# A change to a kernel

A Trainium2 kernel in Tile. Each change is traced through the code before it is run; then its result is given, and at the end why.

## The inputs

From the reference program:

~~~python
D_MODEL = 1024
BATCH = 1
SEQ = 512
DEPTH = 2
CHUNK = 64
Q_BLOCK = 128
NORM_EPS = 1e-6
N_MIXERS = 2
N_GDN_LAYERS = (DEPTH + 1) // 2
N_MLA_LAYERS = DEPTH // 2
GDN_K_HEADS = D_MODEL // 128
GDN_V_HEADS = 2 * GDN_K_HEADS
GDN_HEAD_K = 128
GDN_HEAD_V = 128
GDN_CONV = 4
GDN_KEY_DIM = GDN_K_HEADS * GDN_HEAD_K
GDN_VAL_DIM = GDN_V_HEADS * GDN_HEAD_V
GDN_CONV_DIM = 2 * GDN_KEY_DIM + GDN_VAL_DIM
GDN_IN_DIM = GDN_CONV_DIM + GDN_VAL_DIM + 2 * GDN_V_HEADS
MLA_HEADS = D_MODEL // 128
MLA_Q_RANK = 3 * D_MODEL // 8
MLA_KV_RANK = D_MODEL // 4
MLA_NOPE = 128
MLA_ROPE = 64
MLA_V = 128
MLA_IN_DIM = MLA_Q_RANK + MLA_KV_RANK + MLA_ROPE
ROPE_BASE = 10000.0
D_FF = -(-8 * D_MODEL // (3 * 256)) * 256
kernel_name = "hybrid_gdn_mla_chunk_causal_trunk"
_drawn_inputs = setup_inputs
def setup_inputs(seed: int = 0) -> dict:
    key = jax.random.key(seed)
    ks = jax.random.split(key, 24)
    f32 = jnp.float32
    def dense(k, shape, fan_in):
        return jax.random.normal(k, shape, f32) * fan_in ** -0.5
    def gain(k, shape):
        return 1.0 + 0.02 * jax.random.normal(k, shape, f32)
    x = jax.random.normal(ks[0], (BATCH, SEQ, D_MODEL), f32)
    offsets = jax.random.randint(ks[1], (BATCH, 1), 0, 128) * CHUNK
    positions = (offsets + jnp.arange(SEQ, dtype=jnp.int32)[None, :]).astype(jnp.int32)
    dt = jnp.exp(jax.random.uniform(ks[7], (N_GDN_LAYERS, GDN_V_HEADS), f32,
                                    math.log(1e-3), math.log(1e-1)))
    return {
        "x": x,
        "positions": positions,
        "norm_mix": gain(ks[2], (DEPTH, D_MODEL)),
        "norm_ffn": gain(ks[3], (DEPTH, D_MODEL)),
        "gdn_w_in": dense(ks[4], (N_GDN_LAYERS, D_MODEL, GDN_IN_DIM), D_MODEL),
        "gdn_conv_w": dense(ks[5], (N_GDN_LAYERS, GDN_CONV, GDN_CONV_DIM), GDN_CONV),
        "gdn_a_log": jnp.log(jax.random.uniform(ks[6], (N_GDN_LAYERS, GDN_V_HEADS), f32, 1.0, 16.0)),
        "gdn_dt_bias": dt + jnp.log(-jnp.expm1(-dt)),
        "gdn_out_norm": gain(ks[8], (N_GDN_LAYERS, GDN_HEAD_V)),
        "gdn_w_out": dense(ks[9], (N_GDN_LAYERS, GDN_VAL_DIM, D_MODEL), GDN_VAL_DIM),
        "mla_w_in": dense(ks[10], (N_MLA_LAYERS, D_MODEL, MLA_IN_DIM), D_MODEL),
        "mla_q_norm": gain(ks[11], (N_MLA_LAYERS, MLA_Q_RANK)),
        "mla_w_q_up": dense(ks[12], (N_MLA_LAYERS, MLA_Q_RANK, MLA_HEADS * (MLA_NOPE + MLA_ROPE)), MLA_Q_RANK),
        "mla_kv_norm": gain(ks[13], (N_MLA_LAYERS, MLA_KV_RANK)),
        "mla_w_kv_up": dense(ks[14], (N_MLA_LAYERS, MLA_KV_RANK, MLA_HEADS * (MLA_NOPE + MLA_V)), MLA_KV_RANK),
        "mla_w_out": dense(ks[15], (N_MLA_LAYERS, MLA_HEADS * MLA_V, D_MODEL), MLA_HEADS * MLA_V),
        "ffn_w_gate_up": dense(ks[16], (DEPTH, D_MODEL, 2 * D_FF), D_MODEL),
        "ffn_w_down": dense(ks[17], (DEPTH, D_FF, D_MODEL), D_FF),
        "final_norm": gain(ks[18], (D_MODEL,)),
    }
def setup_inputs(seed=0):
    import zlib
    import numpy as np
    out = dict(_drawn_inputs(seed))
    spreads = {}
    factors = {'norm_ffn': 3.139,
     'gdn_out_norm': 4.427,
     'mla_q_norm': 8.0,
     'mla_kv_norm': 8.0,
     'final_norm': 2.906}
    for name, (base, spread) in spreads.items():
        noise = np.random.default_rng([zlib.crc32(name.encode()), seed]).standard_normal(out[name].shape)
        drawn = base * np.exp(spread * noise) if base else spread * noise
        out[name] = __import__('jax').numpy.asarray(drawn.astype(out[name].dtype))
    for name, factor in factors.items():
        out[name] = (out[name] * factor).astype(out[name].dtype)
    return out
~~~

## The kernel

This version passes the check below. Parts that the changes do not touch are left out, as marked.

~~~python
import math
from contextlib import ExitStack
import numpy as np
import concourse.bass as bass
import concourse.tile as tile
from concourse import mybir
from concourse.masks import make_identity
from concourse._compat import with_exitstack
F32 = mybir.dt.float32
F32R = mybir.dt.float32r
I32 = mybir.dt.int32
AF = mybir.ActivationFunctionType
ALU = mybir.AluOpType
AX = mybir.AxisListType
P = 128
T = 512
D = 1024
KT = D // P
WST = 3
WK = 4
FRONT = (0, 1) * 8
EARLY = 6
SPARE = (2.2, 4.2)
DOWN = ((0, 8), (8, 7), (15, 7))
EPS = 1e-6
DFF = 2816
FT = DFF // P
CH = 64
NCH = T // CH
KH = 8
VH = 16
QR = 3
KVR = 2
RD = 64
PI_LO = 3.1415925
SCALE = 192.0 ** -0.5
def _view(t, off, dims):
    return bass.AP(tensor=t.tensor, offset=t.offset + off, ap=[t.ap[0]] + dims)
@with_exitstack
def tile_trunk(ctx, tc, x, positions, norm_mix, norm_ffn, gdn_w_in, gdn_conv_w, gdn_a_log,
# ... lines 41 to 46 left out
    cp = ctx.enter_context(tc.tile_pool(name="cp", bufs=1))
    wp = ctx.enter_context(tc.tile_pool(name="wp", bufs=2))
    bp = ctx.enter_context(tc.tile_pool(name="bp", bufs=1))
    sp = ctx.enter_context(tc.tile_pool(name="sp", bufs=2))
    pp = ctx.enter_context(tc.tile_pool(name="pp", bufs=2, space=bass.MemoryType.PSUM))
    dp = ctx.enter_context(tc.tile_pool(name="dp", bufs=1, space=bass.MemoryType.DRAM))
    T2_BUFS = 7
    PS_BUFS = {"mm": 2, "sm": 2, "aa": 2, "st": 2}
    def psum(tag, shape=(P, T)):
        return pp.tile(list(shape), F32, name="ps_" + tag, tag=tag, bufs=PS_BUFS[tag])
    def temp(shape, dtype=F32):
        return sp.tile(list(shape), dtype, name="temp", tag="t2", bufs=T2_BUFS)
    def slot(shape, tag, dtype=F32):
        return bp.tile(list(shape), dtype, name="slot_" + tag, tag=tag)
    ident = cp.tile([P, P], F32, name="ident")
    make_identity(nc, ident)
    ones = cp.tile([P, P], F32, name="ones")
    dve.memset(ones, 1.0)
    neghalf = cp.tile([P, 8], F32, name="neghalf")
    dve.memset(neghalf, -0.5)
    x_rows = slot([P, 4, D], "z0")
    mix_rows, gain_rows, conv_rows = temp([16, P]), temp([30, P]), temp([P, P])
    for t in range(4):
        sync.dma_start(x_rows[:, t], x[0, t * P:(t + 1) * P, :])
        if t == 1:
            sync.dma_start(mix_rows, norm_mix.rearrange("l (r p) -> (l r) p", p=P))
    ba_w = temp([P, KT, 32])
    sync.dma_start(ba_w, gdn_w_in[0][:, 6144:6176].rearrange("(k p) c -> p k c", p=P))
    gains = cp.tile([P, 46], F32, name="gains")
    convw = cp.tile([P, 4, 32], F32, name="convw")
    hcol = cp.tile([64, 2], F32, name="hcol")
    ps = psum("aa")
    pe.transpose(ps[:, 0:16], mix_rows, ident[:16, :16])
    dve.tensor_copy(gains[:, 0:16], ps[:, 0:16])
    def load_tables():
        sync.dma_start(conv_rows, gdn_conv_w[0].rearrange("k (t p) -> (k t) p", p=P))
        sync.dma_start(hcol[32:48, 0:1], gdn_a_log[0].rearrange("(h o) -> h o", o=1))
        sync.dma_start(hcol[32:48, 1:2], gdn_dt_bias[0].rearrange("(h o) -> h o", o=1))
        sync.dma_start(gain_rows[0:16, :], norm_ffn.rearrange("l (r p) -> (l r) p", p=P))
        for r0, n, src in ((16, 8, final_norm), (24, 3, mla_q_norm[0]), (27, 2, mla_kv_norm[0]),
                           (29, 1, gdn_out_norm[0])):
            sync.dma_start(gain_rows[r0:r0 + n, :], src.rearrange("(r p) -> r p", p=P))
    def turn_tables():
        ps = psum("aa")
        pe.transpose(ps[:, 0:P], conv_rows, ident)
        dve.tensor_copy(convw, ps[:, 0:P].rearrange("p (k t) -> p k t", k=4))
        ps = psum("aa")
        pe.transpose(ps[:, 0:30], gain_rows, ident[:30, :30])
        dve.tensor_copy(gains[:, 16:46], ps[:, 0:30])
    def gain(row):
        return gains[:, row:row + 1]
    def split(hi, lo, src):
        act.activation(hi, src, AF.Copy)
        return dve.tensor_tensor(lo, src, hi.bitcast(F32), op=ALU.subtract)
    def after(first, then):
        tc.add_manual_dep(then.ins, first.ins.name, mybir.DependencyInfo(
            mybir.DependencyClass.NoSync, mybir.DependencyReason.DATA))
    order, loaded, parted, room, last_split = [], [], [], [], [None]
    def load_next():
        src, nk = order.pop(0)
        st = wp.tile([P, KT, P], F32, name="wst", tag="wst", bufs=WST)
        sync.dma_start(st[:, :nk], src.rearrange("(k p) c -> p k c", p=P))
        loaded.append((st, nk))
    def split_next():
        st, nk = loaded.pop(0)
        pair = ([], [])
        for k0 in range(0, nk, WK):
            n = min(WK, nk - k0)
            if room:
                hi, lo = room.pop(0)
            else:
                hi = wp.tile([P, WK, P], F32R, name="whi", tag="whi", bufs=2 * KT // WK)
                lo = wp.tile([P, WK, P], F32R, name="wlo", tag="wlo", bufs=2 * KT // WK)
            last_split[0] = split(hi[:, :n], lo[:, :n], st[:, k0:k0 + n])
            for part, t in zip(pair, (hi, lo)):
                part.extend(t[:, i] for i in range(n))
        parted.append(pair)
    def weights():
        while order and len(loaded) + len(parted) < 3:
            load_next()
        while loaded and len(parted) < 2:
            split_next()
        return parted.pop(0)
    def columns(src, tiles):
        return [(src[:, t * P:(t + 1) * P], KT) for t in tiles]
    def ffn_units(layer):
        wg, wd = ffn_w_gate_up[layer], ffn_w_down[layer]
        return (columns(wg, [t for m in range(FT) for t in (m, FT + m)])
                + [(wd[k0 * P:(k0 + nk) * P, m * P:(m + 1) * P], nk)
                   for m in range(KT) for k0, nk in DOWN])
    def mm3(o, ah, al, bh, bl, start, stop):
        pe.matmul(o, lhsT=ah, rhs=bh, start=start, stop=False)
        pe.matmul(o, lhsT=ah, rhs=bl, start=False, stop=False)
        return pe.matmul(o, lhsT=al, rhs=bh, start=False, stop=stop)
    def dense(o, w, nk, rh, rl, k0=0, start=True, stop=True):
        for k in range(nk):
            last = mm3(o, w[0][k], w[1][k], rh[k0 + k], rl[k0 + k],
                       start and k == 0, stop and k == nk - 1)
        return last
    def rstd(ssq, n, scale):
        ms = sp.tile([P, 4], F32, name="ms", tag="ms")
        r = sp.tile([P, 4], F32, name="r", tag="rs", bufs=3)
        dve.tensor_scalar(ms[:, :n], ssq, scale, EPS, op0=ALU.mult, op1=ALU.add)
        pool.tensor_tensor(r[:, :n], ms[:, :n], neghalf[:, :n], op=ALU.pow)
        return r
    def token_sum(acc):
        ps = psum("aa")
        for t in range(4):
            pe.matmul(ps[:, t:t + 1], lhsT=acc[:, t * P:(t + 1) * P], rhs=ones[:, 0:1],
                      start=True, stop=True)
        return ps[:, 0:4]
    def spread(r):
        diag = temp([P, 4, P])
        dve.tensor_tensor(diag, ident.unsqueeze(1).broadcast_to([P, 4, P]),
                          r.unsqueeze(2).broadcast_to([P, 4, P]), op=ALU.mult)
        ps = psum("aa")
        pe.matmul(ps, lhsT=ones, rhs=diag.rearrange("p a b -> p (a b)"), start=True, stop=True)
        rb = sp.tile([P, T], F32, name="rb", tag="rb", bufs=2)
        act.activation(rb, ps, AF.Copy)
        return rb
    def add_square(acc, src, first):
        if first:
            act.activation(acc, src, AF.Square)
        else:
            sq = temp([P, T])
            act.activation(sq, src, AF.Square)
            dve.tensor_tensor(acc, acc, sq, op=ALU.add)
    def new_acc():
        return sp.tile([P, T], F32, name="acc", tag="acc", bufs=1)
    def new_h():
        pair = (bp.tile([P, KT, T], F32R, name="h_hi", tag="h_hi"),
                bp.tile([P, KT, T], F32R, name="h_lo", tag="h_lo"))
        return tuple([t[:, k] for k in range(KT)] for t in pair)
    def gained(h, kt, src, row):
        act.activation(h[0][kt], src, AF.Copy, scale=gain(row))
        return dve.scalar_tensor_tensor(h[1][kt], src, gain(row), h[0][kt].bitcast(F32),
                                        op0=ALU.mult, op1=ALU.subtract)
    h = new_h()
    banks = [psum(tag) for tag in ("mm", "sm", "st", "aa") for _ in range(2)]
    ssq = sp.tile([P, 2, 4], F32, name="ssq", tag="ssq")
# ... lines 187 to 208 left out
        last = gained(h, k, banks[k], k)
    gdn = ExitStack()
    gp = gdn.enter_context(tc.tile_pool(name="gp", bufs=2, reuse_waits="tile"))
    w_in = gdn_w_in[0]
    GH = KH // 2
    qks = [slot([P, GH, NCH, 2, CH], "q%d" % g) for g in range(2)]
    qkh = [qks[kh // GH][:, kh % GH] for kh in range(KH)]
    turn, last_mm = [0], [None]
    def project(tags=("mm", "mm")):
        turn[0] += 1
        ps = psum(tags[turn[0] % len(tags)])
        w = weights()
        last_mm[0] = dense(ps, w, KT, h[0], h[1])
        return ps
    def conv(ct, dst, tags=("mm", "st")):
        ps = project(tags)
        y = temp([P, T])
        act.activation(y, ps, AF.Copy, scale=convw[:, 3, ct:ct + 1])
        for s in (1, 2, 3):
            dve.scalar_tensor_tensor(y[:, s:], ps[:, :T - s], convw[:, 3 - s, ct:ct + 1],
                                     y[:, s:], op0=ALU.mult, op1=ALU.add)
        act.activation(dst, y.rearrange("p (c t) -> p c t", c=NCH), AF.Silu)
        return last_mm[0]
# ... lines 232 to 246 left out
    ps = psum("mm")
    dense(ps, [[t[:, k] for k in range(KT)] for t in (bah, bal)], KT, h[0], h[1])
    turn_tables()
    gb_d = dp.tile([2, VH, T], F32, name="gb_d")
    row = temp([64, T])
# ... lines 252 to 264 left out
    def vec(name):
        return gp.tile([P, CH], F32, name=name, tag=name, bufs=1)
# ... lines 267 to 270 left out
    eG, kd = vec("eG"), vec("kd")
    act.activation(eG, G, AF.Exp)
    act.activation(kd, G, AF.Exp, scale=-1.0, bias=G[:, CH - 1:CH])
    dec = bp.tile([P, 3, 32, 32], F32, name="dec", tag="s12")
    H = CH // 2
    def g_i(t):
        return _view(t, 0, [[H, 2], [0, H], [1, H]])
    def g_j(t):
        return _view(t, 0, [[H, 2], [1, H], [0, H]])
# ... lines 280 to 285 left out
    qsum = gp.tile([P, KH, NCH], F32, name="qsum", tag="qsum", bufs=1)
    kk_d = dp.tile([KH, NCH, CH, CH], F32, name="kk_d")
    qk_d = dp.tile([KH, NCH, CH, CH], F32, name="qk_d")
    def gather(dst, src, kh):
        pool.dma_start(dst[kh * 16:(kh + 1) * 16, :],
                       bass.AP(tensor=src.tensor, offset=src.offset,
                               ap=[[0, 2], [CH * CH, NCH], [1, CH * CH]]))
    def gram_k(kh):
        ps = psum("sm")
        for c in range(NCH):
            k = qkh[kh][:, c, 0]
            rows, cols = slice(c % 2 * CH, (c % 2 + 1) * CH), slice(c // 2 * CH, (c // 2 + 1) * CH)
            pe.matmul(ps[rows, cols], lhsT=k, rhs=k, start=True, stop=True)
        sg = temp([P, NCH // 2, CH])
        act.activation(sg, ps[:, 0:4 * CH].rearrange("p (c i) -> p c i", i=CH), AF.Copy)
        pool.dma_start(kk_d[kh].rearrange("(a b) j i -> (b j) a i", b=2), sg)
        gather(gm, kk_d[kh], kh)
    def gram_q(kh):
        ps = psum("sm")
        for c in range(NCH):
            pe.matmul(ps[:, c * CH:(c + 1) * CH], lhsT=qkh[kh][:, c].rearrange("p a b -> p (a b)"),
                      rhs=qkh[kh][:, c, 1], start=True, stop=True)
        sg = temp([P, NCH, CH])
        rows = ps.rearrange("p (c i) -> p c i", i=CH)
        act.activation(sg[:CH], rows[:CH], AF.Copy)
        dve.tensor_tensor(sg[CH:], rows[CH:], ident[CH:, CH:].unsqueeze(1).broadcast_to([CH, NCH, CH]), op=ALU.mult)
        dve.tensor_reduce(qsum[CH:, kh], sg[CH:], op=ALU.add, axis=AX.X)
        pool.dma_start(qk_d[kh].rearrange("c j i -> j c i"), sg[:CH])
        gather(qm, qk_d[kh], kh)
    for kh in range(KH):
        projected = conv(8 + kh, qkh[kh][:, :, 0])
        if kh:
            with tc.issue_after(projected.ins):
                gram_k(kh - 1)
    def blocks(t):
        return (_view(t, 0, [[H * CH + H, 2], [CH, H], [1, H]]), _view(t, H, [[CH, H], [1, H]]))
    def project_v(g, dst, tags):
        for i in range(2 * GH):
            vt = 2 * GH * g + i
            yield conv(16 + vt, dst[:, i // 2, :, i % 2], tags)
    def project_z(g, dst, tags):
        for i in range(2 * GH):
            ps = project(tags)
            act.activation(dst[:, i], ps, AF.Silu)
            yield last_mm[0]
    vs, zs, og, ol = [None] * 2, [None] * 2, [None] * 2, [None] * 2
    def units():
        for kh in range(KH):
            conv(kh, qkh[kh][:, :, 1])
            with tc.issue_after(last_mm[0].ins):
                if kh:
                    gram_q(kh - 1)
                else:
                    gram_k(KH - 1)
            yield 0
        vs[0] = slot([P, GH, NCH, 2, CH], "v0")
        zs[0] = slot([P, 2 * GH, T], "z0")
        va, za = (f(0, t, ("mm", "st")) for f, t in ((project_v, vs[0]), (project_z, zs[0])))
        for i, kind in enumerate(FRONT):
            next(za if kind else va)
            if i == 0:
                with tc.issue_after(last_mm[0].ins):
                    gram_q(KH - 1)
            yield kind
        vs[1] = slot([P, GH, NCH, 2, CH], "v1")
        for _ in project_v(1, vs[1], ("mm", "st")):
            yield 0
    fill = units()
    def dense_tiles(n):
        for _ in range(n):
            next(fill)
    def scratch(shape, name):
        return dp.tile(list(shape), F32, name=name)
    u_d, t_d, pa_d, pb_d, pc_d = (scratch([P, H, H], n) for n in ("u_d", "t_d", "pa_d", "pb_d", "pc_d"))
    qm_d = scratch([P, CH, CH], "qm_d")
    pm = slot([P, 2, H, H], "s8")
    after(last, pool.memset(pm, 0.0))
    pool.memset(_view(pm, 0, [[H * H, 2], [H + 1, H]]), 1.0)
    dense_tiles(EARLY)
    d01, d2 = blocks(gm)
    b2, s1n, vbc = vec("b2"), vec("s1n"), vec("vbc")
    sums, rkq, nt = (gp.tile([P, 2, CH], F32, name=n, tag=n, bufs=1) for n in ("sums", "rkq", "nt"))
    rk = rkq[:, 0]
    def flip(v):
        two = gp.tile([P, 2, CH], F32, name="two", tag="two", bufs=1)
        dve.tensor_copy(two, v.unsqueeze(1).broadcast_to([P, 2, CH]))
        ps = psum("aa")
        with tc.issue_after(last_mm[0].ins):
            pe.transpose(ps[:, 0:P], two.rearrange("p a b -> p (a b)"), ident)
        return ps
    def stacked(ps, name):
        t = gp.tile([P, KH, NCH], F32, name=name, tag=name, bufs=1)
        pv = ps[:, 0:P].rearrange("p (k h c) -> p k h c", k=KH, h=2)
        for hh in range(2):
            dve.tensor_copy(t[hh * CH:(hh + 1) * CH], pv[hh * CH:(hh + 1) * CH, :, hh])
        return t
    def flat(ps, name):
        t = gp.tile([P, P], F32, name=name, tag=name, bufs=1)
        dve.tensor_copy(t, ps[:, 0:P])
        return t
    turned, scan_in = {}, {}
    def inverse():
        sk, lk = sums[:, 0], nt[:, 0]
        dve.tensor_scalar(sk, _view(gm, 0, [[CH + 1, CH]]), 1e-6, None, op0=ALU.add)
        dve.reciprocal(b2, sk)
        dve.tensor_tensor(b2, b2, beta, op=ALU.mult)
        dve.tensor_tensor(d01, d01, dec[:, 0:2], op=ALU.mult)
        yield 3.3
        dve.tensor_tensor(d01, d01, g_i(b2), op=ALU.mult)
        yield 2.3
        dve.tensor_tensor(d2, d2, dec[:, 2], op=ALU.mult)
        dve.tensor_tensor(d2, d2, b2[:, H:].unsqueeze(1).broadcast_to([P, H, H]), op=ALU.mult)
        pool.dma_start(u_d, d2)
        pool.affine_select(out=dec[:, 0:2], in_=dec[:, 0:2], compare_op=ALU.is_ge, fill=0.0, base=0,
                           pattern=[[0, 2], [-1, H], [1, H]], channel_multiplier=0)
        yield 2.4
        for j in range(H - 1):
            n, w = j + 1, H - 1 - j
            tv = temp([P, 2, H * H // 4])[:, :, :n * w].rearrange("p b (c i) -> p b c i", c=n)
            dve.tensor_tensor(tv, pm[:, :, 0:n, j:j + 1].broadcast_to([P, 2, n, w]),
                              _view(gm, j * CH + j + 1, [[H * CH + H, 2], [0, n], [1, w]]), op=ALU.mult)
            dve.tensor_tensor(pm[:, :, 0:n, j + 1:H], pm[:, :, 0:n, j + 1:H], tv, op=ALU.subtract)
            yield 0.4 + 4 * n * w / 960
        for i in range(2):
            t11 = temp([P, H // 2, H])
            dve.tensor_copy(t11, pm[:, 0].rearrange("p c j -> p j c")[:, i * H // 2:(i + 1) * H // 2])
            pool.dma_start(t_d[:, i * H // 2:(i + 1) * H // 2], t11)
        pool.dma_start(pb_d, pm[:, 1])
        pool.dma_start(pa_d, pm[:, 0])
        yield 1.3
    def vectors():
        qs = sums[:, 1]
        dve.tensor_scalar(qs[CH:], qsum[CH:].rearrange("p k c -> p (k c)"), 1e-6, None, op0=ALU.add)
        dve.tensor_copy(qs[:CH], qs[CH:])
        act.activation(nt, sums, AF.Ln)
        act.activation(rkq, nt, AF.Exp, scale=-0.5)
        dve.tensor_tensor(nt, rkq, rkq, op=ALU.mult)
        dve.tensor_tensor(nt, nt, sums, op=ALU.mult)
        dve.tensor_scalar(nt, nt, -0.5, 1.5, op0=ALU.mult, op1=ALU.add)
        dve.tensor_tensor(rkq, rkq, nt, op=ALU.mult)
        yield 1.5
        dve.tensor_scalar(rq.rearrange("p k c -> p (k c)"), rkq[:, 1], P ** -0.5, None, op0=ALU.mult)
        dve.tensor_tensor(rqs, rq, rq, op=ALU.mult)
        dve.tensor_scalar(rqs, rqs, 1.0 / P, None, op0=ALU.mult)
        dve.tensor_tensor(vbc, beta, rk, op=ALU.mult)
        dve.scalar_tensor_tensor(s1n, b2, -1.0, eG, op0=ALU.mult, op1=ALU.mult)
        yield 0.8
        for name, v in (("eGt", eG), ("s1t", s1n), ("kdt", kd)):
            turned[name] = flat(flip(v), name)
            yield 0.6
        ps = psum("aa")
        with tc.issue_after(last_mm[0].ins):
            pe.matmul(ps[:, 0:P], lhsT=_view(ident, CH - 1, [[0, P]]), rhs=turned["eGt"], start=True, stop=True)
        turned["eglt"] = flat(ps, "eglt")
        turned["vbt"] = stacked(flip(vbc), "vbt")
        yield 1.0
        q01, q2 = blocks(qm)
        dve.tensor_tensor(q01, q01, dec[:, 0:2], op=ALU.mult)
        yield 2.2
        dve.tensor_tensor(q2, q2, dec[:, 2], op=ALU.mult)
        pool.memset(_view(qm, H * CH, [[CH, H], [1, H]]), 0.0)
        pool.dma_start(qm_d, qm.rearrange("p (j i) -> p j i", j=CH))
        so = slot([P, 2, 2, GH, P], "s12")
        pool.memset(so, 0.0)
        scan_in["bd"] = so[:, 0], so[:, 1]
        yield 1.2
    rq = gp.tile([P, KH, NCH], F32, name="rq", tag="rq", bufs=1)
    rqs = gp.tile([P, KH, NCH], F32, name="rqs", tag="rqs", bufs=1)
    inv, vec_work = inverse(), vectors()
    owed = 0.0
    def spend(work, us):
        nonlocal owed
        owed += us
        with tc.issue_after(last_split[0].ins):
            while owed > 0:
                cost = next(work, None)
                if cost is None:
                    return False
                owed -= cost
        return True
    for _ in range(KH - EARLY):
        spend(inv, SPARE[0])
        dense_tiles(1)
    for i, kind in enumerate(FRONT):
        if i >= 8:
            spend(vec_work, SPARE[kind] / 2)
            spend(inv, SPARE[kind] / 2)
        else:
            spend(inv, SPARE[kind])
        dense_tiles(1)
    spend(inv, 1000.0)
    spend(vec_work, 1000.0)
    eGt, s1t, kdt, eglt, vbt = (turned[n] for n in ("eGt", "s1t", "kdt", "eglt", "vbt"))
    bdp_t, bdq_t = scan_in["bd"]
    dense_tiles(2)
# ... lines 481 to 483 left out
    dense_tiles(2)
    def merge(a, b, dst, scale):
        for hb in range(2):
            ps = psum("sm")
            for i in range(16):
                for q in range(4):
                    rows = slice(q * H, (q + 1) * H)
                    g = hb * 16 + i
                    pe.matmul(ps[rows, i * H:(i + 1) * H], lhsT=mg[rows, a, g], rhs=mg[rows, b, g],
                              start=True, stop=True)
            act.activation(mg[:, dst, hb * 16:(hb + 1) * 16], ps.rearrange("p (g i) -> p g i", g=16),
                           AF.Copy, scale=scale)
    with tc.issue_after(last_mm[0].ins):
        merge(0, 1, 3, 1.0)
    dense_tiles(1)
    with tc.issue_after(last_mm[0].ins):
        merge(3, 2, 0, -1.0)
    sync.dma_start(pc_d.rearrange("(g q) j i -> (q j) g i", q=4), mg[:, 0])
    dense_tiles(2)
    sb = slot([P, 4 * GH, P], "s8")
    S = sb[:, :2 * GH]
    oc = sb[:, 2 * GH:].rearrange("p (z k) d -> p z k d", z=2)
    pa_v, pb_v, pc_v, q_v = (t.rearrange("(k h c) j i -> h c j k i", k=KH, h=2)
                             for t in (pa_d, pb_d, pc_d, qm_d))
    W = GH * P
    def load_chunk(g, c):
        z = c % 2
        ks = slice(g * GH, (g + 1) * GH)
        bdp, bdq = bdp_t[:, z], bdq_t[:, z]
        for hh in range(2):
            lo, hi = slice(hh * CH, hh * CH + H), slice(hh * CH + H, (hh + 1) * CH)
            for rows, cols, src in ((lo, lo, pa_v), (hi, hi, pb_v), (lo, hi, pc_v)):
                sync.dma_start(bdp[rows, :, cols], src[hh, c][:, ks])
            both = slice(hh * CH, (hh + 1) * CH)
            sync.dma_start(bdq[both, :, both], q_v[hh, c][:, ks])
        return bdp, bdq
    def half(hh):
        return slice(hh * CH, (hh + 1) * CH)
    def heads(t):
        return t[:, 0:W].rearrange("p (k d) -> p k d", k=GH)
    def scan_chunk(g, c):
        bdp, bdq = load_chunk(g, c)
        qk, vT = qks[g], vs[g]
        k0 = g * GH
        inst = lambda k, hh: slice((2 * (k0 + k) + hh) * NCH + c, (2 * (k0 + k) + hh) * NCH + c + 1)
        def cols(t, hh, rows):
            return t.rearrange("p (k h c) -> p k h c", k=KH, h=2)[rows, k0:k0 + GH, hh, c:c + 1].broadcast_to([CH, GH, P])
        def wide(t):
            return t[:, k0:k0 + GH, c:c + 1].broadcast_to([P, GH, P])
        def duo(k2, t):
            return t[:, 2 * k2:2 * k2 + 2]
        def stage(lhs, rhs, evac):
            ps = psum("sm")
            for k2 in range(GH // 2):
                for k in (2 * k2, 2 * k2 + 1):
                    pe.matmul(ps[:, k * P:(k + 1) * P], lhsT=lhs[:, k], rhs=rhs[:, k],
                              start=True, stop=True)
                evac(k2, duo(k2, heads(ps)))
        ps = psum("sm")
        for k in range(GH):
            pe.transpose(ps[:, k * P:(k + 1) * P], vT[:, k, c].rearrange("p a b -> p (a b)"), ident)
        vb = sp.tile([P, GH, P], F32, name="vb", tag="rb", bufs=2)
        dve.tensor_tensor(vb, heads(ps), wide(vbt), op=ALU.mult)
        if c < NCH - 1:
            ps = psum("sm")
            for k in range(GH):
                pe.transpose(ps[0:CH, k * P:(k + 1) * P], qk[:, k, c, 0], ident)
            ks = temp([P, GH, P])
            for hh in range(2):
                dve.tensor_tensor(ks[half(hh)], heads(ps)[0:CH], cols(kdt, hh, slice(0, CH)), op=ALU.mult)
        o_c = oc[:, c % 2]
        rr = vb
        if c:
            rr = temp([P, GH, P])
            for k2 in range(GH // 2):
                ps = psum("aa")
                for k in (2 * k2, 2 * k2 + 1):
                    kS = ps[:, (k % 2) * 2 * P:(k % 2 + 1) * 2 * P]
                    pe.matmul(kS, lhsT=qk[:, k, c].rearrange("p a b -> p (a b)"),
                              rhs=S[:, 2 * k:2 * k + 2].rearrange("p a b -> p (a b)"), start=True, stop=True)
                    for hh in range(2):
                        dve.scalar_tensor_tensor(rr[half(hh), k], kS[0:CH, hh * P:(hh + 1) * P],
                                                 s1t[0:CH, inst(k, hh)], vb[half(hh), k],
                                                 op0=ALU.mult, op1=ALU.add)
                        act.activation(o_c[half(hh), k], kS[CH:P, hh * P:(hh + 1) * P], AF.Copy,
                                       scale=eGt[CH:P, inst(k, hh)])
        vn = temp([P, GH, P])
        stage(bdp, rr, lambda k2, ps: act.activation(duo(k2, vn), ps, AF.Copy))
        if c < NCH - 1:
            st = [psum("st") for _ in range(2)]
            for k in range(GH):
                for hh in range(2):
                    new = st[hh][:, k * P:(k + 1) * P]
                    pe.matmul(new, lhsT=ks[half(hh), k], rhs=vn[half(hh), k], start=True, stop=True)
                    if c:
                        dve.scalar_tensor_tensor(S[:, 2 * k + hh], S[:, 2 * k + hh], eglt[:, inst(k, hh)],
                                                 new, op0=ALU.mult, op1=ALU.add)
                    else:
                        dve.tensor_copy(S[:, 2 * k + hh], new)
        if c:
            stage(bdq, vn, lambda k2, ps: dve.tensor_tensor(duo(k2, o_c), duo(k2, o_c), ps, op=ALU.add))
        else:
            stage(bdq, vn, lambda k2, ps: act.activation(duo(k2, o_c), ps, AF.Copy))
        return o_c
    squared = [None]
    def scan_norm(g, c, o_c):
        k0 = g * GH
        ss = gp.tile([P, GH], F32, name="ss", tag="ss")
        for k in range(GH):
            junk = gp.tile([P, P], F32, name="junk2", tag="junk2", bufs=1)
            squared[0] = act.activation(junk, o_c[:, k], AF.Square, accum_out=ss[:, k:k + 1])
        rn = gp.tile([P, GH], F32, name="rn", tag="rn")
        dve.tensor_tensor(ss, ss, rqs[:, k0:k0 + GH, c], op=ALU.mult)
        dve.tensor_scalar(ss, ss, EPS, None, op0=ALU.add)
        pool.tensor_tensor(rn, ss, neghalf[:, :GH], op=ALU.pow)
        return rn
    def scan_out(g, c, o_c, rn):
        dve.tensor_tensor(rn, rn, rq[:, g * GH:(g + 1) * GH, c], op=ALU.mult)
        dve.tensor_tensor(o_c, o_c, rn.unsqueeze(2).broadcast_to([P, GH, P]), op=ALU.mult)
        ps = psum("sm")
        for k in range(GH):
            pe.transpose(ps[:, k * P:(k + 1) * P], o_c[:, k], ident)
        zc = zs[g][:, :, c * CH:(c + 1) * CH]
        return dve.scalar_tensor_tensor(zc, ps.rearrange("p (v t) -> p v t", t=CH), gain(45), zc,
                                        op0=ALU.mult, op1=ALU.mult)
    def gate_room(g):
        og[g] = slot([P, 2 * GH, T], "q%d" % g, F32R)
        ol[g] = slot([P, 2 * GH, T], "v%d" % g, F32R)
    def gate(g, heads, tokens):
        split(og[g][:, heads, tokens], ol[g][:, heads, tokens], zs[g][:, heads, tokens])
    zs[1] = slot([P, 2 * GH, T], "z1")
    filler = project_z(1, zs[1], ("mm", "mm"))
    def scan(g, late, between):
        for c in range(NCH):
            o_c = scan_chunk(g, c)
            if late is not None:
                scan_out(*late)
            late = (g, c, o_c, scan_norm(g, c, o_c))
            between(c)
        return late
    def beside(c):
        for _ in range(2 if c < 2 else 1):
            if next(fill, None) is None:
                next(filler, None)
    late = scan(0, None, beside)
    xT = slot([P, KT, T], "z0")
    x_rows = slot([P, 4, D], "h_lo")
    for t in range(4):
        sync.dma_start(x_rows[:, t], x[0, t * P:(t + 1) * P, :])
    def project_out(g, m):
        ps = psum("mm")
        w = weights()
        dense(ps, w, KT, [og[g][:, i] for i in range(KT)], [ol[g][:, i] for i in range(KT)])
        return ps
    def first_out(c):
        ps = project_out(0, c)
        px = psum("sm")
        for t in range(4):
            pe.transpose(px[:, t * P:(t + 1) * P], x_rows[:, t, c * P:(c + 1) * P], ident)
        act.activation(xT[:, c], px, AF.Copy)
        dve.tensor_tensor(xT[:, c], xT[:, c], ps, op=ALU.add)
    def second_half(c):
        if c == 0:
            for _ in filler:
                pass
            gate_room(0)
            for i in range(2 * GH):
                gate(0, i, slice(0, T))
        else:
            first_out(c - 1)
    late = scan(1, late, second_half)
    first_out(KT - 1)
    done = scan_out(*late)
    gate_room(1)
    early, final = slice(0, T - CH), slice(T - CH, T)
    with tc.issue_after(squared[0].ins):
        for i in range(2):
            gate(1, i, early)
        with tc.issue_after(done.ins):
            gate(1, slice(0, 2 * GH), final)
            for i in range(2, 2 * GH):
                gate(1, i, early)
# ... lines 666 to 668 left out
    def finish(m, gain_row):
        if gain_row is not None:
            gained(h, m, xT[:, m], gain_row + m)
        add_square(acc, xT[:, m], m == 0)
    for m in range(KT):
        ps = project_out(1, m)
        dve.tensor_tensor(xT[:, m], xT[:, m], ps, op=ALU.add)
        finish(m, 16)
    def ffn(gain_row, rb):
# ... lines 678 to 684 left out
        for m in range(FT):
            pg, pu = psum("mm"), psum("sm" if m % 2 else "st")
            w = weights()
            dense(pg, w, KT, h[0], h[1])
            w = weights()
            dense(pu, w, KT, h[0], h[1])
            if m == 0:
                rb = rb()
            g = temp([P, T])
            dve.tensor_tensor(g, pg, rb, op=ALU.mult)
            act.activation(g, g, AF.Silu)
            dve.tensor_tensor(g, g, pu, op=ALU.mult)
            split(mh[m], ml[m], g)
        acc = new_acc()
        if gain_row is not None:
            h = new_h()
        for m in range(KT if gain_row is not None else KT - 1):
# ... lines 702 to 713 left out
    def outward(m):
        g = temp([P, T])
        act.activation(g, xT[:, m], AF.Copy, scale=gain(32 + m))
        ps = psum("sm" if m % 2 else "st")
        for t in range(4):
            pe.transpose(ps[:, t * P:(t + 1) * P], g[:, t * P:(t + 1) * P], ident)
        act.activation(y_rows[:, :, m * P:(m + 1) * P], ps.rearrange("p (t c) -> p t c", t=4), AF.Copy)
# ... lines 721 to 726 left out
        for half in range(2):
# ... lines 728 to 756 left out
    def norm_scale():
        return spread(rstd(token_sum(acc), 4, 1.0 / D))
    ffn(8, norm_scale)
    mla = ExitStack()
    mp = mla.enter_context(tc.tile_pool(name="mp", bufs=2, reuse_waits="tile"))
    pos = temp([P, T], I32)
    sync.dma_start(pos, bass.AP(tensor=positions.tensor, offset=positions.offset, ap=[[0, P], [1, T]]))
    freq = cp.tile([P, 2], F32, name="freq")
# ... lines 765 to 770 left out
    PI = math.pi
    MAGIC = 12582912.0
# ... lines 773 to 778 left out
    for name, shift in (("cosT", PI / 2), ("sinT", 0.0)):
        n = temp([P, T])
        tb = mp.tile([P, T], F32, name=name, tag=name, bufs=1)
# ... lines 782 to 801 left out
    def latent(t0, n, dst, gain_row, width):
        nonlocal acc, rb1
        lacc = temp([P, T])
        for m in range(n):
# ... lines 806 to 811 left out
            add_square(lacc, raw[:, t0 + m], m == 0)
        def scale():
            rb = spread(rstd(token_sum(lacc), 4, 1.0 / width))
            for m in range(n):
                y = raw[:, t0 + m]
                dve.scalar_tensor_tensor(y, y, gain(gain_row + m), rb, op0=ALU.mult, op1=ALU.mult)
                split(dst[:, 0, m], dst[:, 1, m], y)
        return scale
    def rotate(ps, rb):
        u = temp([P, T])
        v = temp([P, T])
        for q in range(4):
            a, b = 32 * q, 32 * (q ^ 1)
            dve.tensor_tensor(v[a:a + 32], ps[b:b + 32], sinT[a:a + 32], op=ALU.mult)
        dve.tensor_tensor(u, ps, cosT, op=ALU.mult)
        dve.tensor_tensor(u, u, v, op=ALU.add)
        if rb is not None:
            dve.tensor_tensor(u, u, rb, op=ALU.mult)
        return u
    scale_q = latent(0, QR, cq, 40, QR * P)
    st = wp.tile([P, KT, RD], F32, name="wst_kr", tag="wst", bufs=WST)
# ... lines 833 to 836 left out
    sv = st.rearrange("p k (w e) -> p k e w", e=2)
# ... lines 838 to 859 left out
    def pair_weights(pair):
        pair_w.clear()
        for i in range(2):
            hd = 2 * pair + i
            st = wp.tile([P, KT * P], F32, name="wst", tag="wst", bufs=WST)
# ... lines 865 to 868 left out
            first, second = ([wp.tile([P, WK, P], F32R, name=n, tag=n, bufs=2 * KT // WK)
# ... lines 870 to 879 left out
    def head_q(hd):
        ps = psum("mm")
        dense(ps, pair_w[hd % 2], QR, *lat_q)
        split(kq[:, hd % 2, 0], kq[:, hd % 2, 1], ps)
    def head_k(hd):
        ps = psum("mm")
        dense(ps, [t[QR:] for t in pair_w[hd % 2]], KVR, *lat_kv)
        split(kq[:, hd % 2, 2], kq[:, hd % 2, 3], ps)
    def pair_rope(pair):
        ps = psum("mm")
        dense(ps, [t[5:] for t in pair_w[0]], QR, *lat_q)
        u = rotate(ps, None)
        for i, rows in enumerate((low, high)):
            t = rp[:, (2 * pair + i) % 3]
            for half in (low, high):
                act.activation(t[half, 1], u[rows], AF.Copy)
            dve.tensor_tensor(t[low, 0], u[rows], t[rows, 1].bitcast(F32), op=ALU.subtract)
    def v_weights(half):
        st = wp.tile([P, KVR, 4, P], F32, name="wst", tag="wst", bufs=WST)
        hi, lo = (kq_w[:, i, :, half].rearrange("p k (h c) -> p k h c", h=4) for i in range(2))
        for k in range(KVR):
            sync.dma_start(st[:, k], wkv[k * P:(k + 1) * P, 4 * half:4 * half + 4, 1])
        split(hi, lo, st)
        return hi, lo
    pT = slot([P, 2, 4, T], "z1", F32R)
    def attend(hd):
        z = kq[:, hd % 2]
        q, k, qr = (z[:, 0], z[:, 1]), (z[:, 2], z[:, 3]), rp[:, hd % 3]
        for b in range(4):
# ... lines 909 to 915 left out
            mx = mp.tile([P, 4], F32, name="mx", tag="mx", bufs=4)
            dve.tensor_reduce(mx[:, 0:1], o, op=ALU.max, axis=AX.X)
            dve.tensor_scalar(mx[:, 1:2], mx[:, 0:1], -SCALE, None, op0=ALU.mult)
            p = mp.tile([P, T], F32, name="p", tag="p", bufs=2)
# ... lines 920 to 928 left out
        vs = slice((hd % 4) * P, (hd % 4 + 1) * P)
# ... lines 930 to 971 left out
        ps = psum("mm")
# ... lines 973 to 978 left out
_INS = ["x", "positions", "norm_mix", "norm_ffn", "gdn_w_in", "gdn_conv_w", "gdn_a_log", "gdn_dt_bias",
        "gdn_out_norm", "gdn_w_out", "mla_w_in", "mla_q_norm", "mla_w_q_up", "mla_kv_norm",
        "mla_w_kv_up", "mla_w_out", "ffn_w_gate_up", "ffn_w_down", "final_norm"]
def kernel(**inputs):
# ... lines 983 to 987 left out
    args = [nc.dram_tensor(n, a.shape, mybir.dt.from_np(a.dtype), kind="ExternalInput").ap()
            for n, a in arrays.items()]
    out = nc.dram_tensor("out_y", [1, T, D], F32, kind="ExternalOutput").ap()
# ... lines 991 to 995 left out
~~~

## The check

Each version is built for the chip and then run in the instruction-level simulator with its race detector on. The run must end, and the outputs must be finite and agree with the reference within bounds. A version can fail by a data race, a semaphore race, a deadlock, NaN or inf, wrong values, a read of memory that it has not written, or a refusal by the build. The simulator fills memory that was never written with NaN and refuses most reads of bytes that still belong to an earlier tile. Tile gives a tile its slot at its first write; tiles of one tag take their slots in the order in which the code first writes them, while other ready work may be reordered; a deadlock over slots is found when the kernel is built.

## Change 1, to the kernel above

~~~diff
--- before.py
+++ after.py
@@ -101,6 +101,13 @@
     def after(first, then):
         tc.add_manual_dep(then.ins, first.ins.name, mybir.DependencyInfo(
             mybir.DependencyClass.NoSync, mybir.DependencyReason.DATA))
+    ordered = {"on": False, "last": None}
+    def pin(ins):
+        if ordered["on"]:
+            if ordered["last"] is not None:
+                after(ordered["last"], ins)
+            ordered["last"] = ins
+        return ins
     order, loaded, parted, room, last_split = [], [], [], [], [None]
     def load_next():
         src, nk = order.pop(0)
@@ -135,9 +142,9 @@
                 + [(wd[k0 * P:(k0 + nk) * P, m * P:(m + 1) * P], nk)
                    for m in range(KT) for k0, nk in DOWN])
     def mm3(o, ah, al, bh, bl, start, stop):
-        pe.matmul(o, lhsT=ah, rhs=bh, start=start, stop=False)
-        pe.matmul(o, lhsT=ah, rhs=bl, start=False, stop=False)
-        return pe.matmul(o, lhsT=al, rhs=bh, start=False, stop=stop)
+        pin(pe.matmul(o, lhsT=ah, rhs=bh, start=start, stop=False))
+        pin(pe.matmul(o, lhsT=ah, rhs=bl, start=False, stop=False))
+        return pin(pe.matmul(o, lhsT=al, rhs=bh, start=False, stop=stop))
     def dense(o, w, nk, rh, rl, k0=0, start=True, stop=True):
         for k in range(nk):
             last = mm3(o, w[0][k], w[1][k], rh[k0 + k], rl[k0 + k],
@@ -348,7 +355,7 @@
                     gram_q(KH - 1)
             yield kind
         vs[1] = slot([P, GH, NCH, 2, CH], "v1")
-        for _ in project_v(1, vs[1], ("mm", "st")):
+        for _ in project_v(1, vs[1], ("mm", "mm")):
             yield 0
     fill = units()
     def dense_tiles(n):
@@ -430,15 +437,20 @@
         dve.tensor_tensor(vbc, beta, rk, op=ALU.mult)
         dve.scalar_tensor_tensor(s1n, b2, -1.0, eG, op0=ALU.mult, op1=ALU.mult)
         yield 0.8
-        for name, v in (("eGt", eG), ("s1t", s1n), ("kdt", kd)):
-            turned[name] = flat(flip(v), name)
-            yield 0.6
+        ps = flip(eG)
+        eGf = flat(ps, "eGf")
+        turned["eGt"] = stacked(ps, "eGt")
+        yield 0.9
+        turned["kdt"] = flat(flip(kd), "kdt").rearrange("p (k h c) -> p h k c", k=KH, h=2)
+        yield 0.6
+        for name, v in (("s1t", s1n), ("vbt", vbc)):
+            turned[name] = stacked(flip(v), name)
+            yield 0.7
         ps = psum("aa")
         with tc.issue_after(last_mm[0].ins):
-            pe.matmul(ps[:, 0:P], lhsT=_view(ident, CH - 1, [[0, P]]), rhs=turned["eGt"], start=True, stop=True)
-        turned["eglt"] = flat(ps, "eglt")
-        turned["vbt"] = stacked(flip(vbc), "vbt")
-        yield 1.0
+            pe.matmul(ps[:, 0:P], lhsT=_view(ident, CH - 1, [[0, P]]), rhs=eGf, start=True, stop=True)
+        turned["eglt"] = flat(ps, "eglt").rearrange("p (v c) -> p v c", c=NCH)
+        yield 0.4
         q01, q2 = blocks(qm)
         dve.tensor_tensor(q01, q01, dec[:, 0:2], op=ALU.mult)
         yield 2.2
@@ -521,70 +533,60 @@
         return slice(hh * CH, (hh + 1) * CH)
     def heads(t):
         return t[:, 0:W].rearrange("p (k d) -> p k d", k=GH)
-    def scan_chunk(g, c):
-        bdp, bdq = load_chunk(g, c)
-        qk, vT = qks[g], vs[g]
-        k0 = g * GH
-        inst = lambda k, hh: slice((2 * (k0 + k) + hh) * NCH + c, (2 * (k0 + k) + hh) * NCH + c + 1)
-        def cols(t, hh, rows):
-            return t.rearrange("p (k h c) -> p k h c", k=KH, h=2)[rows, k0:k0 + GH, hh, c:c + 1].broadcast_to([CH, GH, P])
-        def wide(t):
-            return t[:, k0:k0 + GH, c:c + 1].broadcast_to([P, GH, P])
-        def duo(k2, t):
-            return t[:, 2 * k2:2 * k2 + 2]
-        def stage(lhs, rhs, evac):
-            ps = psum("sm")
-            for k2 in range(GH // 2):
-                for k in (2 * k2, 2 * k2 + 1):
-                    pe.matmul(ps[:, k * P:(k + 1) * P], lhsT=lhs[:, k], rhs=rhs[:, k],
-                              start=True, stop=True)
-                evac(k2, duo(k2, heads(ps)))
+    def wide(t, g, c):
+        return t[:, g * GH:(g + 1) * GH, c:c + 1].broadcast_to([P, GH, P])
+    def pairs(t, p):
+        return t[:, 2 * p:2 * p + 2]
+    def prepare(g, c):
+        mats = load_chunk(g, c)
         ps = psum("sm")
         for k in range(GH):
-            pe.transpose(ps[:, k * P:(k + 1) * P], vT[:, k, c].rearrange("p a b -> p (a b)"), ident)
+            pin(pe.transpose(ps[:, k * P:(k + 1) * P], vs[g][:, k, c].rearrange("p a b -> p (a b)"), ident))
         vb = sp.tile([P, GH, P], F32, name="vb", tag="rb", bufs=2)
-        dve.tensor_tensor(vb, heads(ps), wide(vbt), op=ALU.mult)
+        dve.tensor_tensor(vb, heads(ps), wide(vbt, g, c), op=ALU.mult)
+        ks = None
         if c < NCH - 1:
             ps = psum("sm")
             for k in range(GH):
-                pe.transpose(ps[0:CH, k * P:(k + 1) * P], qk[:, k, c, 0], ident)
+                pin(pe.transpose(ps[0:CH, k * P:(k + 1) * P], qks[g][:, k, c, 0], ident))
             ks = temp([P, GH, P])
             for hh in range(2):
-                dve.tensor_tensor(ks[half(hh)], heads(ps)[0:CH], cols(kdt, hh, slice(0, CH)), op=ALU.mult)
-        o_c = oc[:, c % 2]
-        rr = vb
-        if c:
-            rr = temp([P, GH, P])
-            for k2 in range(GH // 2):
-                ps = psum("aa")
-                for k in (2 * k2, 2 * k2 + 1):
-                    kS = ps[:, (k % 2) * 2 * P:(k % 2 + 1) * 2 * P]
-                    pe.matmul(kS, lhsT=qk[:, k, c].rearrange("p a b -> p (a b)"),
-                              rhs=S[:, 2 * k:2 * k + 2].rearrange("p a b -> p (a b)"), start=True, stop=True)
-                    for hh in range(2):
-                        dve.scalar_tensor_tensor(rr[half(hh), k], kS[0:CH, hh * P:(hh + 1) * P],
-                                                 s1t[0:CH, inst(k, hh)], vb[half(hh), k],
-                                                 op0=ALU.mult, op1=ALU.add)
-                        act.activation(o_c[half(hh), k], kS[CH:P, hh * P:(hh + 1) * P], AF.Copy,
-                                       scale=eGt[CH:P, inst(k, hh)])
-        vn = temp([P, GH, P])
-        stage(bdp, rr, lambda k2, ps: act.activation(duo(k2, vn), ps, AF.Copy))
-        if c < NCH - 1:
-            st = [psum("st") for _ in range(2)]
+                dve.tensor_tensor(ks[half(hh)], heads(ps)[0:CH], kdt[0:CH, hh, g * GH:(g + 1) * GH, c:c + 1]
+                                  .broadcast_to([CH, GH, P]), op=ALU.mult)
+        return mats, vb, ks
+    def recall(g, c, vb):
+        both = [psum("aa") for _ in range(2)]
+        for z in range(2):
             for k in range(GH):
                 for hh in range(2):
-                    new = st[hh][:, k * P:(k + 1) * P]
-                    pe.matmul(new, lhsT=ks[half(hh), k], rhs=vn[half(hh), k], start=True, stop=True)
-                    if c:
-                        dve.scalar_tensor_tensor(S[:, 2 * k + hh], S[:, 2 * k + hh], eglt[:, inst(k, hh)],
-                                                 new, op0=ALU.mult, op1=ALU.add)
-                    else:
-                        dve.tensor_copy(S[:, 2 * k + hh], new)
-        if c:
-            stage(bdq, vn, lambda k2, ps: dve.tensor_tensor(duo(k2, o_c), duo(k2, o_c), ps, op=ALU.add))
-        else:
-            stage(bdq, vn, lambda k2, ps: act.activation(duo(k2, o_c), ps, AF.Copy))
-        return o_c
+                    pin(pe.matmul(both[z][half(hh), k * P:(k + 1) * P], lhsT=qks[g][:, k, c, z],
+                                  rhs=S[:, 2 * k + hh], start=True, stop=True))
+        rr = temp([P, GH, P])
+        dve.tensor_tensor(rr, heads(both[0]), wide(s1t, g, c), op=ALU.mult)
+        dve.tensor_tensor(rr, rr, vb, op=ALU.add)
+        dve.tensor_tensor(oc[:, c % 2], heads(both[1]), wide(eGt, g, c), op=ALU.mult)
+        if c < NCH - 1:
+            for p in range(2):
+                sv = S[:, 4 * p:4 * p + 4]
+                pool.tensor_tensor(sv, sv, eglt[:, 2 * GH * g + 4 * p:2 * GH * g + 4 * p + 4, c:c + 1]
+                                   .broadcast_to([P, 4, P]), op=ALU.mult)
+        return rr
+    def products(lhs, rhs):
+        ps = psum("sm")
+        for k in range(GH):
+            pin(pe.matmul(ps[:, k * P:(k + 1) * P], lhsT=lhs[:, k], rhs=rhs[:, k], start=True, stop=True))
+        return heads(ps)
+    def advance(c, ks, vn):
+        for hh in range(2):
+            st = psum("st")
+            for k in range(GH):
+                pin(pe.matmul(st[:, k * P:(k + 1) * P], lhsT=ks[half(hh), k], rhs=vn[half(hh), k],
+                              start=True, stop=True))
+            sv = S.rearrange("p (k h) d -> p h k d", h=2)[:, hh]
+            if c:
+                dve.tensor_tensor(sv, sv, heads(st), op=ALU.add)
+            else:
+                dve.tensor_copy(sv, heads(st))
     squared = [None]
     def scan_norm(g, c, o_c):
         k0 = g * GH
@@ -596,13 +598,13 @@
         dve.tensor_tensor(ss, ss, rqs[:, k0:k0 + GH, c], op=ALU.mult)
         dve.tensor_scalar(ss, ss, EPS, None, op0=ALU.add)
         pool.tensor_tensor(rn, ss, neghalf[:, :GH], op=ALU.pow)
-        return rn
-    def scan_out(g, c, o_c, rn):
-        dve.tensor_tensor(rn, rn, rq[:, g * GH:(g + 1) * GH, c], op=ALU.mult)
+        dve.tensor_tensor(rn, rn, rq[:, k0:k0 + GH, c], op=ALU.mult)
         dve.tensor_tensor(o_c, o_c, rn.unsqueeze(2).broadcast_to([P, GH, P]), op=ALU.mult)
+        return g, c, o_c
+    def scan_out(g, c, o_c):
         ps = psum("sm")
         for k in range(GH):
-            pe.transpose(ps[:, k * P:(k + 1) * P], o_c[:, k], ident)
+            pin(pe.transpose(ps[:, k * P:(k + 1) * P], o_c[:, k], ident))
         zc = zs[g][:, :, c * CH:(c + 1) * CH]
         return dve.scalar_tensor_tensor(zc, ps.rearrange("p (v t) -> p v t", t=CH), gain(45), zc,
                                         op0=ALU.mult, op1=ALU.mult)
@@ -613,19 +615,39 @@
         split(og[g][:, heads, tokens], ol[g][:, heads, tokens], zs[g][:, heads, tokens])
     zs[1] = slot([P, 2 * GH, T], "z1")
     filler = project_z(1, zs[1], ("mm", "mm"))
-    def scan(g, late, between):
+    def scan(g, ready, late, between):
         for c in range(NCH):
-            o_c = scan_chunk(g, c)
+            (bdp, bdq), vb, ks, rr = ready
+            vps = products(bdp, rr)
+            vn = temp([P, GH, P])
+            for p in range(2):
+                act.activation(pairs(vn, p), pairs(vps, p), AF.Copy)
             if late is not None:
                 scan_out(*late)
-            late = (g, c, o_c, scan_norm(g, c, o_c))
+            if c < NCH - 1:
+                advance(c, ks, vn)
+            o_c = oc[:, c % 2]
+            ops = products(bdq, vn)
+            if c:
+                dve.tensor_tensor(o_c, o_c, ops, op=ALU.add)
+            else:
+                act.activation(o_c, ops, AF.Copy)
+            ready = None
+            if c < NCH - 1:
+                mats, vb, ks = prepare(g, c + 1)
+                ready = mats, vb, ks, recall(g, c + 1, vb)
+            elif g == 0:
+                mats, vb, ks = prepare(1, 0)
+                ready = mats, vb, ks, vb
+            late = scan_norm(g, c, o_c)
             between(c)
-        return late
+        return ready, late
     def beside(c):
-        for _ in range(2 if c < 2 else 1):
-            if next(fill, None) is None:
-                next(filler, None)
-    late = scan(0, None, beside)
+        if next(fill, None) is None:
+            next(filler, None)
+    ordered.update(on=True, last=last_mm[0])
+    mats, vb, ks = prepare(0, 0)
+    ready, late = scan(0, (mats, vb, ks, vb), None, beside)
     xT = slot([P, KT, T], "z0")
     x_rows = slot([P, 4, D], "h_lo")
     for t in range(4):
@@ -639,9 +661,10 @@
         ps = project_out(0, c)
         px = psum("sm")
         for t in range(4):
-            pe.transpose(px[:, t * P:(t + 1) * P], x_rows[:, t, c * P:(c + 1) * P], ident)
+            pin(pe.transpose(px[:, t * P:(t + 1) * P], x_rows[:, t, c * P:(c + 1) * P], ident))
         act.activation(xT[:, c], px, AF.Copy)
         dve.tensor_tensor(xT[:, c], xT[:, c], ps, op=ALU.add)
+    outs = iter(range(KT))
     def second_half(c):
         if c == 0:
             for _ in filler:
@@ -649,11 +672,13 @@
             gate_room(0)
             for i in range(2 * GH):
                 gate(0, i, slice(0, T))
-        else:
-            first_out(c - 1)
-    late = scan(1, late, second_half)
-    first_out(KT - 1)
+        elif c < NCH - 1:
+            first_out(next(outs))
+    _, late = scan(1, ready, late, second_half)
+    for m in outs:
+        first_out(m)
     done = scan_out(*late)
+    ordered["on"] = False
     gate_room(1)
     early, final = slice(0, T - CH), slice(T - CH, T)
     with tc.issue_after(squared[0].ins):
~~~

### Trace

1. The hunks in order.
- `pin`: NoSync edges from each TensorE instruction to the previous pinned one; no memory.
- `mm3`: its three matmuls go through `pin`.
- `project_v(1, …)`: PSUM tags "mm","mm" instead of "mm","st".
- `vectors`: new gp tile `eGf`; `eGt` and `s1t` become `stacked` [P, KH, NCH]; `kdt` and `eglt` become views; tag "aa".
- `scan_chunk` is replaced by `prepare` ("sm", "rb", "t2"), `recall` ("aa" twice, "t2", `oc`, GpSimd on `S`), `products` ("sm") and `advance` ("st").
- `scan_norm` takes over the scaling of `o_c`; `scan_out` keeps the transposes.
- `scan` is pipelined: `recall(g, c+1)` is traced inside trip c; `beside` runs one unit per trip; pinning goes on.
- `first_out` is pinned and driven by `outs`; pinning goes off before `gate_room(1)`.

2. Do the new layouts index the right values? Partitions of `vec` tiles are (k h c), 8·2·8 = 128. After `flip`, rows are (copy, token) and columns (k h c). `stacked` yields t[hh·64+tok, k, c]. In `recall`, `both[z][half(hh), k*P:…]` has rows (hh, tok), so `wide(s1t, g, c)` and `wide(eGt, g, c)` match. z=0 is k (`qkh[kh][:, :, 0]`) and goes to `rr`; z=1 is q and goes to `oc`. For `eglt`, "p (v c)" gives v = 2k+h, and `S[:, 4p:4p+4]` pairs with v = 8g+4p…, as the old `inst` did. The `kdt` slice [0:64, hh, 4g:4g+4, c] equals the old `cols`. The indices hold.

3. Is one PSUM tile read by two engines in `vectors`? `flat(ps, "eGf")` and `stacked(ps, "eGt")` are all VectorE copies. `eGf` is written by `flat` before the matmul that reads it. No fault.

4. Are the `recall` operands legal? lhsT is [128, 64], the output covers 64 partitions from 0 or 64, which is column tiling with a single row tile. Each matmul has `start=True, stop=True`, so cleared bits cost no data. `advance` gives each row tile hh its own `psum("st")`. GpSimd touches `S` and `eglt`, both SBUF. Each VectorE op has at most one PSUM input, and two-SBUF-input ops start at partition 0. The Trainium skill, page "PSUM — Partial Sum Buffer", states that different column tiles may share a bank while row tiles may not; both uses comply.

5. Is the decay of S applied once per update? Trip 0: `advance(0)` copies. `recall(g,1)` reads S, then GpSimd scales S by `eglt[c=1]`, ordered as a write after those reads. Trip 1: `advance(1)` adds. `recall(g,7)` skips the decay and trip 7 skips `advance`. For g=1, `prepare(1,0)` passes `vb` as `rr`, and `advance(0)` overwrites S after `recall(0,7)` has read it. This equals the old S·eglt + new.

6. Is `oc` overwritten early? Trip c traces `scan_out(late)` for chunk c−1, reading `oc[:, (c-1)%2]`, before `recall(c+1)` writes that same half. `scan_norm(c)` works on `oc[:, c%2]`. At g=1, c=0, `scan_out(0,7)` reads `oc[1]`, `oc[0]` is written by ScalarE, then `recall(1,1)` writes `oc[1]`. The `bd` halves: `load_chunk(c+1)` writes half (c+1)%2 after both products of chunk c−1. All writes follow their reads in trace order.

7. Are the filler units done in time? Before the scan, units consumed are 6+2+16+2+2+1+2 = 31 of 8+16+8 = 32 (lines 481 to 483 are left out). One `fill` unit remains: `beside(0)`. Every `yield` in `units` gives 0 or 1, never None. `beside(1..7)` then run z1 projections 0..6, and `second_half(0)` runs the eighth. `vs[1]` is complete long before `prepare(1,0)` at trip 7. `gate_room(0)` reuses "q0" and "v0", last read in `recall(0,7)` and `prepare(0,7)`, both earlier. `gate(0,…)` follows `scan_out(0,7)`. `outs`: c=1..6 take 0..5, the loop takes 6 and 7. All eight run.

8. Can slots deadlock in trips of g=0? A slot wait is safe when the freeing readers are traced earlier and themselves wait for nothing traced later. "sm" per trip: vps, scan_out, ops, vT, kT, each read at once. "aa": both slots are freed within `recall`. "t2" with 7 slots: vn, ks, rr per trip, plus a few; at most about five live. "rb" with 2 slots: vb(c+1) is read in the same `recall`; vb(1,0) lives to trip (1,0) beside vb(0,7), already freed. No forward wait there.

9. Does `x_rows = slot([P, 4, D], "h_lo")` still get its data without blocking? Its four sync DMAs are traced before `scan(1, …)` and wait for the release of h_lo. That release needs the eighth z1 projection, traced later in `second_half(0)`. The passing code has the same forward wait: it also left projections for `second_half(0)`. What matters is what that projection now depends on.

10. With pinning, the eighth projection follows, on TensorE, everything in trip (1,0): `products(bdp, rr)`, `scan_out`, `advance`, `products(bdq, vn)`, `prepare(1,1)` transposes and `recall(1,1)`. The products use `bd` half 0, loaded by `prepare(1,0)`, traced before the x_rows DMAs. `load_chunk(1,1)` is traced after them, but its readers are in trip (1,1), after the projection. So the chunk loads close.

11. Its weights: `weights()` keeps three units loaded and two split. The call for projection 6 returns its pair and leaves one pair parted and one unit loaded. The eighth projection pops the parted pair, whose DMA and split are traced before the x_rows DMAs. The `load_next` in that call serves a later unit. The projection needs no sync DMA traced after x_rows, so no cycle forms even if the queue keeps trace order.

12. `xT = slot(…, "z0")` is first written in `first_out(0)` at c=1, after `gate(0,…)` has read `zs[0]`. In `first_out`, the `px` transposes are pinned after `project_out`'s matmuls, whose inputs `og[0]`, `ol[0]` are traced earlier. "mm": `ps` is read at the end of the same call.

13. Does a pin edge point forward? The first edge targets `last_mm[0]`, traced earlier. The `merge` matmuls are unpinned and already issued after their own `last_mm`. All edges point back in trace order. After the scan, `issue_after(squared[0].ins)` and `issue_after(done.ins)` also point back. `gate_room(1)` waits on q1, last read in `recall(1,7)`. Lines 666 to 668 are left out.

14. Space: `eGf` adds 512 bytes per partition; `eGt` and `s1t` shrink from 512 to 256 each. Net growth is about nil.

15. Weighing: indices, decay order and buffer reuse close. The riskiest new ordering is the pinned eighth z1 projection that frees "h_lo" for x_rows; it is closed by `while loaded and len(parted) < 2`, which has its weights split beforehand. The riskiest data access is `recall` writing `oc[:, c % 2]`, closed by the earlier `scan_out(*late)`. A slot deadlock under pinning stays the main residual risk. The forecast is a pass.

Verdict before the run: it passes the check (chance of passing: 72 in 100).

### Result

The version passed the check. It also gave the right result on a Trainium2 chip.

## Why change 1 passed

A near version failed with a data race:

~~~text
PsumBankConflict: PSUM bank conflict (core 0): PE WRITE(ps_st_2549) and the earlier PE WRITE(ps_st_2549) both use PSUM bank 6, partitions 0-31, and nothing orders them: the earlier instruction is PE instruction #1397 and engine PE is only synchronized with PE instructions through #1396. PSUM collision: two Tensor Engine matmuls from different row tiles (stationary operands at SBUF partitions 0 and 64, tiling mode 64x128) write the same PSUM bank quadrant (partitions 0-127 and 0-127) without ordering. The PE array runs different row tiles of one tiling mode concurrently; on trn2 this is NRT error 1004 (PSUM_COLLISION) at 4 or more fp32 columns per matmul and silently wrong sums at 1-2 columns [cut]
~~~

From that version to this one:

~~~diff
--- before.py
+++ after.py
@@ -578,16 +578,14 @@
         return heads(ps)
     def advance(c, ks, vn):
-        for p in range(2):
+        for hh in range(2):
             st = psum("st")
-            for k in (2 * p, 2 * p + 1):
-                for hh in range(2):
-                    i = 2 * (k - 2 * p) + hh
-                    pin(pe.matmul(st[:, i * P:(i + 1) * P], lhsT=ks[half(hh), k], rhs=vn[half(hh), k],
-                                  start=True, stop=True))
-            sv, new = S[:, 4 * p:4 * p + 4], st.rearrange("p (v d) -> p v d", d=P)
+            for k in range(GH):
+                pin(pe.matmul(st[:, k * P:(k + 1) * P], lhsT=ks[half(hh), k], rhs=vn[half(hh), k],
+                              start=True, stop=True))
+            sv = S.rearrange("p (k h) d -> p h k d", h=2)[:, hh]
             if c:
-                dve.tensor_tensor(sv, sv, new, op=ALU.add)
+                dve.tensor_tensor(sv, sv, heads(st), op=ALU.add)
             else:
-                dve.tensor_copy(sv, new)
+                dve.tensor_copy(sv, heads(st))
     squared = [None]
     def scan_norm(g, c, o_c):
~~~

The most fragile place is `advance`. Its matmuls take `lhsT=ks[half(hh), k]` from partition 0 or 64, so they belong to two row tiles. Each writes `st[:, k * P:(k + 1) * P]`, which is all 128 partitions by 128 columns.

The rule comes from the Trainium skill, page "PSUM — Partial Sum Buffer". Different row tiles of one tiling mode may not write one bank and quadrant at the same time, and two such writes raise error 1004 from 4 fp32 columns up. The message agrees with the page.

The lines `for hh in range(2):` and `st = psum("st")` keep the kernel right. Each row tile gets its own tile, and tag "st" has two slots. A slot is reused only after VectorE has read `heads(st)`. The kernel before the change had the same protection in `st[hh]`.

The near version took one `st` per `p` and put both `hh` into it, at columns `i = 2 * (k - 2 * p) + hh`. The message shows one tile, `ps_st_2549`, in bank 6, with stationary operands at partitions 0 and 64. The pair is likely hh=0 and hh=1 of one `k`. Disjoint columns did not separate them. `pin` did not either, since its NoSync edge fixes only issue order. The near version on a chip: not run.

The trace in hindsight. Step 4 decided it: each row tile has its own `psum("st")`. Step 15 ranked other accesses as riskier.

Step 9 is false in "it also left projections for `second_half(0)`". The old `beside` ran 2, 2, then 1 unit per trip. With one `fill` unit left, the z1 projections ran 1+2+1+1+1+1+1 = 8 by `beside(6)`, so none remained. The forward wait of x_rows on "h_lo" is new with this change, and steps 10 and 11 closed it on their own.

Step 7's count of 31 rested on left-out lines holding no `dense_tiles`, and step 13 also passed over left-out lines. The result settles the doubt about a slot deadlock under pinning.

To carry over. When a change regroups matmuls whose stationary operands start at different partitions (0 and 64 here) and whose outputs cover the same quadrants, check that each row tile writes its own PSUM tile. Disjoint columns and an issue-order edge do not keep them apart.
